# A change to a kernel

A Trainium2 kernel in raw Bass. Each change is traced through the code before it is run; then its result is given, and at the end why.

## The inputs

From the reference program:

~~~python
D_MODEL = 1024
BATCH = 1
SEQ = 256
DEPTH = 2
N_A_LAYERS = DEPTH // 2
N_B_LAYERS = DEPTH - N_A_LAYERS
EPS = 1e-6
NEG_INF = -1e30
GDN_QK_HEADS = 8
GDN_V_HEADS = 16
GDN_HEAD_DIM = 128
GDN_QK_DIM = GDN_QK_HEADS * GDN_HEAD_DIM
GDN_V_DIM = GDN_V_HEADS * GDN_HEAD_DIM
GDN_CONV_DIM = 2 * GDN_QK_DIM + GDN_V_DIM
GDN_IN_DIM = GDN_CONV_DIM + GDN_V_DIM + 2 * GDN_V_HEADS
GDN_CONV_WIDTH = 4
GDN_CHUNK = 64
SWA_Q_HEADS = 16
SWA_KV_HEADS = 4
SWA_GROUP = SWA_Q_HEADS // SWA_KV_HEADS
SWA_HEAD_DIM = 64
SWA_WINDOW = 128
SWA_BLOCK = 128
REL_BUCKETS = 32
REL_MAX_DISTANCE = 128
D_FF = 2816
FFN_CONV_WIDTH = 3
DEPTH_2 = 1
CHUNK = 64
Q_BLOCK = 128
GLA_HEADS = 4
GLA_DK = 128
GLA_DV = 256
GLA_LOWRANK = 16
GLA_GATE_TEMP = 16.0
MLA_HEADS = 8
MLA_Q_LORA = 384
MLA_KV_LORA = 256
MLA_NOPE = 128
MLA_ROPE = 64
MLA_V = 128
ROPE_THETA = 10000.0
D_FF_2 = ((8 * D_MODEL // 3 + 255) // 256) * 256
NORM_EPS = 1e-6
D_IN = sum(IN_SPLITS)
GLA_WIDTH = GLA_HEADS * GLA_DV
def setup_inputs(seed=0):
    out = dict(first_inputs(seed))
    for name, value in second_inputs(seed + 1).items():
        if name != "x":
            out[name + "_2"] = value
    return out
def setup_inputs(seed=0):
    import zlib
    import numpy as np
    out = dict(_drawn_inputs(seed))
    spreads = {}
    factors = {'kv_norm_w': 6.245,
     'b_norm_w': 8.0,
     'b_sinks': 15.092,
     'gla_norm_2': 27.816,
     'q_norm_2': 8.0,
     'kv_norm_2': 8.0,
     'b_gate_2': 8.0,
     'post_mix_norm_2': 3.307,
     'pre_ffn_norm_2': 3.408,
     'post_ffn_norm_2': 49.477,
     'b_a2_2': 3.87}
    for name, (base, spread) in spreads.items():
        noise = np.random.default_rng([zlib.crc32(name.encode()), seed]).standard_normal(out[name].shape)
        drawn = base * np.exp(spread * noise) if base else spread * noise
        out[name] = jnp.asarray(drawn.astype(out[name].dtype))
    for name, factor in factors.items():
        out[name] = (out[name] * factor).astype(out[name].dtype)
    return out
~~~

## The kernel

This version passes the check below. Parts that the changes do not touch are left out, as marked.

~~~python
from contextlib import ExitStack
import numpy as np
import concourse.bass as bass
from concourse import mybir
F32 = mybir.dt.float32
F32R = mybir.dt.float32r
I32 = mybir.dt.int32
ALU = mybir.AluOpType
ACT = mybir.ActivationFunctionType
AX = mybir.AxisListType
P = 128
SEQ, NT = 256, 2
D, KD = 1024, 8
UNIT = 1024
RING = 6
EPS = 1e-6
BIG = 1e30
# ... lines 18 to 20 left out
FF, NF = 2816, 22
AH, AHD = 16, 64
GH, GDV = 4, 256
# ... lines 24 to 34 left out
UNITS = _n
# ... lines 36 to 43 left out
NCOLS = _n
# ... lines 45 to 58 left out
def build(nc, x, stream, cols, tabs, rows, w_a2, rel_table, positions, out, band_scratch):
    with ExitStack() as ctx:
# ... lines 61 to 64 left out
        def sems(stage, names):
            return Named(**{n: sem(f"{stage}_{n}") for n in names.split()})
        raw = sb("raw", [P, RING, UNIT])
        whi = sb("whi", [P, RING, UNIT], F32R)
        wlo = sb("wlo", [P, RING, UNIT], F32R)
        xpair = sb("xpair", [P, 16, 2 * SEQ], F32R)
        xhi, xlo = xpair[:, :, 0:SEQ], xpair[:, :, SEQ:2 * SEQ]
        fhi = sb("fhi", [P, 4, SEQ], F32R)
        flo = sb("flo", [P, 4, SEQ], F32R)
        rbc = sb("rbc", [P, SEQ])
        resid = sb("resid", [P, NT, D])
        scr = sb("scr", [P, NT, D])
        col = sb("col", [P, NCOLS])
# ... lines 78 to 80 left out
        small = sb("small", [P, 48])
        stat = sb("stat", [P, 72])
# ... lines 83 to 93 left out
        ps = [ctx.enter_context(nc.psum_tensor(f"bank{b}", [P, 512], F32)) for b in range(6)]
# ... lines 95 to 102 left out
        ident, ones, tri = tabv("ident"), tabv("ones"), tabv("tri")
        landed = [sem(f"landed{s}") for s in range(RING)]
        hi_ready, lo_ready, unit_done = sem("hi_ready"), sem("lo_ready"), sem("unit_done")
# ... lines 106 to 126 left out
        def three(out_ap, a_hi, a_lo, b_hi, b_lo, start, stop):
            nc.tensor.matmul(out_ap, a_hi, b_hi, start=start, stop=False)
            nc.tensor.matmul(out_ap, a_hi, b_lo, start=False, stop=False)
            return nc.tensor.matmul(out_ap, a_lo, b_hi, start=False, stop=stop)
# ... lines 131 to 136 left out
        def pairs_still(pe, n, bank, on_the_way=None, at=0):
# ... lines 138 to 161 left out
        def tokens_still(pe, n, banks, slots, width, ah, al, first, last, halves_first=False, bank_done=None):
# ... lines 163 to 177 left out
        def half_still(pe, n, h, slot, first, last=False):
# ... lines 179 to 194 left out
        dve_link = chain(nc.vector, "dve_chain")
        act_link = chain(nc.scalar, "act_chain")
        root_tmp = sb("root_tmp", [P, 32])
# ... lines 198 to 204 left out
        def inverse_root_of_one(dve, y, w, n, eps, tmp, done=None):
# ... lines 206 to 211 left out
        TURNS = {"a": [("a_norm", 0)], "ffn0": [("ffn0_norm", 0)], "b": [("kv_norm", 0), ("b_norm", 8)],
# ... lines 213 to 216 left out
        RAW = {"ffn0": 0, "b": 1, "ffn1": 2, "mix": 3, "ffn2": 4}
# ... lines 218 to 226 left out
        def keep_clock(pe, bank, n):
            for _ in range(n // 4):
                pe.matmul(bank[:], ident, tab[:, 0:512], start=True, stop=True)
            for _ in range(n % 4):
                pe.matmul(bank[:, 0:P], ident, ident, start=True, stop=True)
        def split_of(key, copy=0):
            return lambda k: TB[key].split + 8 * copy + k + 1
        def hi_of(act, key, copy, k):
            name, slot = TURNS[key][copy]
# ... lines 236 to 238 left out
            act.activation(xhi[:, slot + k, :], turn_bank(key, k // 2)[:, k % 2 * SEQ:k % 2 * SEQ + SEQ],
                           ACT.Copy, scale=weight_of(name, k)).then_inc(TR.hi, 1)
        def lo_of(dve, key, copy, k):
            name, slot = TURNS[key][copy]
            dve.wait_ge(TR.hi, split_of(key, copy)(k | 1))
            dve.scalar_tensor_tensor(xlo[:, slot + k, :], turn_bank(key, k // 2)[:, k % 2 * SEQ:k % 2 * SEQ + SEQ],
                                     weight_of(name, k), xhi[:, slot + k, :].bitcast(F32), ALU.mult,
                                     ALU.subtract).then_inc(TR.lo, 1)
        NORMS = {k: i for i, k in enumerate(["a", "ffn0", "b", "ffn1", "final", "mix", "post_mix",
                                             "ffn2", "post_ffn"])}
# ... lines 249 to 255 stand in the diff
        def square(act, key, i, src, junk):
            c = 8 * NORMS[key] + i
            act.activation(junk, src, ACT.Square, accum_out=stat[:, c:c + 1]).then_inc(squares, 1)
        def root_dve(dve, key, pad, done=None, first=None):
            b, n = 8 * NORMS[key], NORMS[key]
            y, w, tmp = root_of(key), pad[:, 0:2], pad[:, 2:4]
            dve.wait_ge(squares, 4 * n + 4)
            for t in range(NT):
                ins = dve.tensor_scalar(w[:, t:t + 1], stat[:, b + t:b + t + 1], stat[:, b + 2 + t:b + 3 + t],
                                        -0.5 / D, ALU.add, ALU.mult)
            dve_link(ins)
            if first is not None:
                for t in range(NT):
                    c = root_of(first)[:, t:t + 1]
                    ins = dve.tensor_scalar(w[:, t:t + 1], w[:, t:t + 1], c, c, ALU.mult, ALU.mult)
                dve_link(ins)
            dve_link(dve.tensor_scalar(w, w, -0.5 * EPS, None, ALU.add))
            dve_link(dve.tensor_scalar(y.bitcast(I32), w.bitcast(I32), -0.5,
# ... lines 274 to 283 left out
        def raw_act(act, key, norm, last, junk=scr, beside=None):
# ... lines 285 to 341 left out
        def half_both(pe, n, bank, t, k):
            pe.wait_ge(TR.lo, TB["ffn2"].split + 8 * t + k + 1)
            pe.wait_ge(lo_ready, n.u + 1)
            w, own, last = slice(k * P, k * P + P), slice(t * P, t * P + P), t == 1 and k == KD - 1
# ... lines 346 to 348 left out
        def halves_still(pe, units, outs):
# ... lines 350 to 356 left out
            for k in range(KD):
# ... lines 358 to 360 left out
                for n, o in zip(units, outs):
                    mm = half_both(pe, n, o, 1, k)
                    if k == KD - 1:
                        mm.then_inc(unit_done, 1)
        def half_root_dve(dve, key, t, pad):
            b, y, w, tmp = 8 * NORMS[key], root_of(key)[:, t:t + 1], pad[:, 0:1], pad[:, 1:2]
            dve.wait_ge(squares, 4 * NORMS[key] + 2 * t + 2)
            dve_link(dve.tensor_scalar(w, stat[:, b + t:b + t + 1], stat[:, b + 2 + t:b + 3 + t], -0.5 / D, ALU.add, ALU.mult))
            dve_link(dve.tensor_scalar(w, w, -0.5 * EPS, None, ALU.add))
            dve_link(dve.tensor_scalar(y.bitcast(I32), w.bitcast(I32), -0.5,
                                       float(0x5F3759DF - 0x400000 - 0x40000000), ALU.mult, ALU.add))
            for _ in range(3):
                dve_link(dve.scalar_tensor_tensor(tmp, w, y, y, ALU.mult, ALU.mult))
                dve_link(dve.scalar_tensor_tensor(y, tmp, 1.5, y, ALU.add, ALU.mult))
        def last_two_still(pe, units, slots, ah, al, order=BANKS, next_key=None):
            for i, (t, h, cols) in enumerate(order):
                if i == 3 and next_key:
                    turn_pair(pe, next_key, 0)
                    turn_pair(pe, next_key, 1)
                tok = slice(t * P, t * P + P)
                for n, slot in zip(units, slots):
                    pe.wait_ge(lo_ready, n.u + 1)
                    mm = three(ACC[t][h], ah[:, slot, tok], al[:, slot, tok], whi[:, n.s, cols], wlo[:, n.s, cols],
                               False, n is units[1])
                    if i == 3:
                        mm.then_inc(unit_done, 1)
                if i < 3:
                    mm.then_inc(RS.bank, 1)
        def two_still(pe, key, units, outs):
            pe.wait_ge(RS.added, 4 * RAW[key] + 3)
            for k in range(KD):
                if k in (2, 3):
                    turn_pair(pe, key, k)
                pe.wait_ge(TR.lo, split_of(key)(k))
                for n, o in zip(units, outs):
                    pe.wait_ge(lo_ready, n.u + 1)
                    w = slice(k * P, k * P + P)
                    if key == "b":
                        mm = three(o, whi[:, n.s, w], wlo[:, n.s, w], xhi[:, k, :], xlo[:, k, :], k == 0, k == KD - 1)
                    else:
                        mm = both(o, whi[:, n.s, w], wlo[:, n.s, w], k, k == 0, k == KD - 1)
                    if k == KD - 1:
                        mm.then_inc(unit_done, 1)
        def bcast_root(pe, key, norm, bank):
            pe.wait_ge(RS.root, RAW[key] + 1)
            for t in range(NT):
                mm = pe.matmul(bank[:, t * P:t * P + P], root_of(norm)[:, t:t + 1].broadcast_to([P, P]), ident,
                               start=True, stop=True)
            mm.then_inc(RS.bcast, 1)
        FS = sems("ffn", "low summed scaled first tap conv silu act hi lo")
# ... lines 411 to 419 left out
        ACC = [[ps[0][:], ps[1][:]], [ps[2][:], ps[3][:]]]
        def ffn_unit(f, j, i, what):
            b = BASE[f"ffn{f}"]
            if what == "down":
                return unit(b + (3 * j + 6 if j < NF - 5 else 2 * NF + j), 2 * i)
            half = 0 if what == "gate" else 1
            return unit(b + half + (2 * j if j < 2 else 3 * j - 2 if j < NF - 2 else 3 * j - 3 if j == NF - 2 else 3 * j - 4), 2 * i)
        FKEY = ("ffn0", "ffn1", "ffn2")
        def ffn_pe(pe, f, conv, next_key=None):
# ... lines 429 to 442 left out
            def down(j, i, first=False):
# ... lines 444 to 446 left out
            first_tile = [ffn_unit(f, 0, 0, what) for what in ("gate", "val")], [ffn_bank(0, 0), ffn_bank(0, 1)]
            if key == "ffn2":
# ... lines 449 to 453 left out
            pe.wait_ge(RS.copied, RAW[key] + 1)
            down(0, 0, first=True)
            with pe.Fori(0, 4) as i:
                for j in (3, 4, 5, 6):
                    up(j, i)
                    down(j - 2, i)
            up(19, 0)
            up(20, 0)
            up(21, 0)
            down(17, 0)
            down(18, 0)
            down(19, 0)
            pe.wait_ge(s.lo, before + NF)
            last_two_still(pe, [ffn_unit(f, j, 0, "down") for j in (NF - 2, NF - 1)], [(NF - 2) % 4, (NF - 1) % 4], fhi, flo,
                           BANKS if conv else HALVES, next_key)
        def ffn_act(act, f, conv, beside=None):
            s, before = FS, NF * f
            def low_part(j, i, half, n):
                act.wait_ge(unit_done, n.u + 1)
                if j >= 1:
                    act.wait_ge(s.summed, 2 * (before + j - 1 + 4 * i) + half + 1)
                act.activation(ffn_low[:, half, :], ffn_bank(j, half)[:, SEQ:2 * SEQ], ACT.Copy).then_inc(s.low, 1)
            def first_tap(j, i, half, dst):
                tile, src = j + 4 * i, ffn_bank(j, half)[:, 0:SEQ]
                act.wait_ge(s.scaled, 2 * (before + tile) + half + 1)
                if j >= 2:
                    act.wait_ge(s.act, before + tile - 1)
                if conv:
                    act.activation(dst[:, j % 2, :], src, ACT.Identity, bias=colv(f"bias{f}", tile + half * NF),
                                   scale=colv(f"conv{f}", 88 + tile + half * NF)).then_inc(s.first, 1)
                else:
                    act.activation(dst[:, j % 2, :], src, ACT.Silu).then_inc(s.silu, 1)
            def high_part(j, i):
                act.wait_ge(s.act, before + j + 4 * i + 1)
                if j >= 4:
                    act.wait_ge(unit_done, ffn_unit(f, j - 4, i, "down").u + 1)
                act.activation(fhi[:, j % 4, :], ffn_product(j), ACT.Copy).then_inc(s.hi, 1)
            def tile_of(j, i):
# ... lines 492 to 499 left out
                if conv:
                    first_tap(j, i, 1, ffn_v)
                    act.wait_ge(s.conv, 2 * (before + j + 4 * i) + 1)
# ... lines 503 to 566 left out
        CV = sems("conv", "root bcast root_copied scaled first conv silu square turned copied_k")
# ... lines 568 to 583 left out
        band = sb("band", [P, 384])
# ... lines 585 to 650 left out
        def qk_pe(pe):
# ... lines 652 to 657 left out
            mm.then_inc(unit_done, 1)
            for b in range(16):
                if b == 3:
                    pe.wait_ge(GT.copied, 1)
                if b >= 4:
                    pe.wait_ge(CV.conv, b - 3)
                if b == 0:
                    n = unit(BASE["qk"])
                    pe.wait_ge(FIRST.lo, 1)
                    for k in range(KD):
# ... lines 668 to 670 left out
                        mm = three(proj_bank(0)[:, 0:SEQ], whi[:, n.s, w], wlo[:, n.s, w], xhi[:, k, :], xlo[:, k, :],
                                   k == 0, k == KD - 1)
                    mm.then_inc(unit_done, 1)
                else:
                    weights_still(pe, unit(BASE["qk"] + b), [proj_bank(b)[:, 0:SEQ]], KD, 0)
                if b == 0:
                    pe.wait_ge(GT.copied, 1)
                    for t in range(NT):
                        mm = pe.transpose(ps[7][:, t * 32:t * 32 + 32], cba[0:32, t * P:t * P + P], ident[0:32, 0:32])
                    mm.then_inc(GT.ba, 1)
                    pe.wait_ge(CV.root, 1)
                    for t in range(NT):
                        mm = pe.matmul(ps[6][:, t * P:t * P + P], root_of("a")[:, t:t + 1].broadcast_to([P, P]), ident,
                                       start=True, stop=True)
                    mm.then_inc(CV.bcast, 1)
                if b == 6:
# ... lines 687 to 693 stand in the diff
                    pe.wait_ge(IN.band, 1)
                    pe.matmul(ps[7][:, 0:32], tri, gsc[:, G * 32:G * 32 + 32], start=True, stop=True)
                    pe.matmul(ps[7][:, 32:64], ones, gsc[:, G * 32:G * 32 + 32], start=True,
                              stop=True).then_inc(GT.cum, 1)
                if b == 3:
                    turn_block(pe, 0)
                if b >= 3:
                    turn_block(pe, b - 2)
        def conv_scaled(dve, b):
            dve.wait_ge(unit_done, (BASE["qk"] + b if b < 16 else BASE["v"] + b - 16) + 1)
            bank = proj_bank(b)[:, 0:SEQ]
            dve.tensor_tensor(bank, bank, rbc[:], ALU.mult).then_inc(CV.scaled, 1)
        def conv_first(act, b):
# ... lines 707 to 711 left out
            act.activation(cy[:, b % 2, :], proj_bank(b)[:, 0:SEQ], ACT.Copy,
                           scale=colv("conv_a", 96 + b)).then_inc(CV.first, 1)
        def conv_taps(dve, b):
# ... lines 715 to 722 left out
            ins.then_inc(CV.conv, 1)
# ... lines 724 to 732 left out
        def sum_squares(act, b):
            act.wait_ge(CV.turned, b + 1)
            for t in range(NT):
# ... lines 736 to 738 left out
                act.activation(csq, turn_bank_of(b)[:, t * P:t * P + P], ACT.Square,
                               accum_out=gsc[:, c:c + 1]).then_inc(CV.square, 1)
# ... lines 741 to 760 left out
        def scratch(bank, i, n=16):
            return bank[:, i * 32:i * 32 + n].rearrange("p (t g) -> p t g", t=NT)
        def key_roots(dve):
            w, tmp, rk = (scratch(ps[7], i) for i in (2, 3, 4))
# ... lines 765 to 774 left out
        def query_roots(dve):
            w, tmp = (scratch(ps[4], i) for i in range(2))
# ... lines 777 to 866 left out
        def z_act(act):
            act.wait_ge(GT.cum_copied, 1)
            def decays(g):
                act.wait_ge(DN.sums, g + 1)
                for i in range(4):
                    ins = act.activation(DA[:, 4 * g + i, :], ps[6 + g % 2][:, i * P:i * P + P], ACT.Exp,
                                         bias=scalar(NGC, i // 2, 2 * g + i % 2))
# ... lines 874 to 897 left out
            def silu_z(c, order=(0, 1)):
                for t in order:
                    act.activation(ZS[:, t, c * 512:c * 512 + 512], z_bank(c, t)[:], ACT.Silu,
                                   scale=root_of("a")[:, t:t + 1]).then_inc(DN.z_silu, 1)
            for u in range(3, 12):
                refill(act, BASE["z"] + u)
                if u == 4:
                    act.wait_ge(DN.w_made, 1)
                    act.activation(TN[0:32, :, 32:64], ones[0:32, 0:32].unsqueeze(1).broadcast_to([32, 32, 32]), ACT.Copy,
                                   scale=0.0).then_inc(DN.cleared, 1)
# ... lines 908 to 919 left out
        def solve_dve(dve):
# ... lines 921 to 944 left out
            for j in range(1, 31):
                n = 31 - j
                tmp = outer[:, 0:n * j].rearrange("p (a b) -> p a b", a=n)
# ... lines 948 to 1122 left out
        def delta_act(act):
            def first_values(g):
                act.wait_ge(DN.vn1p, g + 1)
                for i, dst in ((V1D, VN_STATE), (RK2B, VN_OUT)):
                    for r in range(2):
                        ins = act.activation(dst[:, r * P:r * P + P], ps[4][:, r * P:r * P + P], ACT.Copy,
                                             scale=scalar(i, 0, 2 * g + r))
# ... lines 1130 to 1135 left out
            def query_states(g):
                act.wait_ge(DN.r2, g + 1)
                for r in range(2):
                    ins = act.activation(S1[:, r * P:r * P + P], ps[6][:, SEQ + r * P:SEQ + r * P + P], ACT.Copy,
                                         scale=scalar(EGC, 1, 2 * g + r))
                ins.then_inc(DN.qs, 1)
            def second_values(g):
                act.wait_ge(DN.vn2p, g + 1)
                for r in range(2):
                    ins = act.activation(VN_OUT[:, r * P:r * P + P], ps[4][:, r * P:r * P + P], ACT.Copy,
                                         scale=scalar(RK2B, 1, 2 * g + r))
# ... lines 1147 to 1305 left out
        SW = sems("swa", "bias rows cleared copied copied_v")
# ... lines 1307 to 1392 left out
        def swa_act(act):
# ... lines 1394 to 1402 left out
            def exps(b):
                act.wait_ge(AT.maxed, b + 1)
                for r in range(2):
                    for t, own in enumerate((slice(0, P + 1), slice(P + 1, 386))):
                        ins = act.activation(SP[b % 2][:, r, own], SP[b % 2][:, r, own], ACT.Exp, scale=-1.0,
                                             bias=att(0, AH)[:, 2 * b + r, t:t + 1], accum_out=att(1, AH)[:, 2 * b + r, t:t + 1])
# ... lines 1409 to 1435 left out
        def swa_dve(dve):
# ... lines 1437 to 1446 left out
            def maxima(b):
# ... lines 1448 to 1450 left out
                for r in range(2):
                    for t, own in enumerate((slice(0, P + 1), slice(P + 1, 386))):
                        j = 2 * b + r
                        ins = dve.tensor_tensor_reduce(SP[b % 2][:, r, own], ps[4 + r][:, own],
                                                       bias_[:, j, t:t + (P + 1, SEQ + 1)[t]], 1.0, BIG, ALU.add, ALU.min,
                                                       accum_out=att(0, AH)[:, j, t:t + 1])
# ... lines 1457 to 1480 left out
        MX = sems("mix", "w_a2 row_gate row_post row_ffn copied fed la_made la_x la_ln la suffix decays kdec "
                  "c_squares c_ready c_turned c_hi c_lo gates_in sigmoid kv state o o_squares gated uq_copied up_copied "
                  "keys_turned roped ogla_bank ya_used omla_half mixed")
# ... lines 1484 to 1501 left out
        row_ffn, _t = carve(_t, D)
# ... lines 1503 to 1507 left out
        junk, _t = carve(0, NT, D)
# ... lines 1509 to 1512 left out
        OSQ, CSQ = att_stat[:, 32:48], att_stat[:, 64:72]
# ... lines 1514 to 1701 left out
        def block2_act(act):
# ... lines 1703 to 1729 left out
            for i, (src, width) in enumerate(((CQ, QL), (CKV, KVL))):
                for t in range(NT):
                    act.activation(LX[:, t, 0:width], src[:, t, :], ACT.Square,
                                   accum_out=CSQ[:, 2 * i + t:2 * i + t + 1]).then_inc(MX.c_squares, 1)
# ... lines 1734 to 1738 left out
            def chunk(c):
                name = CHUNKS[c]
                last = BASE[name[:-1]] + int(name[-1]) * 4 + 3
# ... lines 1742 to 1756 left out
            for t, h, cols in BANKS:
                act.activation(resid[:, t, cols], scr[:, t, cols], ACT.Copy,
                               scale=root_of("final")[:, t:t + 1]).then_inc(rescaled, 1)
# ... lines 1760 to 1765 left out
            for n, (bank, name, ks, slot) in enumerate(((4, "q_norm", (0, 1), 8), (5, "q_norm", (2,), 10),
                                                        (6, "kv2_norm", (0, 1), 11))):
                act.wait_ge(MX.c_turned, n + 1)
                for i, k in enumerate(ks):
                    act.activation(xhi[:, slot + i, :], ps[bank][:, i * SEQ:i * SEQ + SEQ], ACT.Copy,
                                   scale=colv(name, k)).then_inc(MX.c_hi, 1)
            chunk(4)
            def squares_of(t):
                act.wait_ge(MX.o, t + 1)
                for h in range(GH):
                    own = slice(h * GDV, h * GDV + GDV)
                    ins = act.activation(OG[:, t, own], ps[4 + h // 2][:, h % 2 * GDV:h % 2 * GDV + GDV], ACT.Square,
                                         accum_out=OSQ[:, t * GH + h:t * GH + h + 1])
# ... lines 1779 to 1843 left out
            def mixed_square(n):
                t, h, cols = HALVES[n]
                if n < 3:
                    act.wait_ge(RS.bank, 3 * RAW["ffn2"] + n + 1)
                else:
                    act.wait_ge(unit_done, BASE["ffn2"])
                b, c = 8 * NORMS["post_mix"], 2 * h + t
                act.activation(junk[:, t, cols], ACC[t][h], ACT.Square, accum_out=stat[:, b + c:b + c + 1]).then_inc(squares, 1)
            def added_square(n):
                t, h, cols = HALVES[n]
                act.wait_ge(RS.added, 4 * RAW["ffn2"] + n + 1)
                b, c = 8 * NORMS["ffn2"], 2 * h + t
                act.activation(scr[:, t, cols], resid[:, t, cols], ACT.Square, accum_out=stat[:, b + c:b + c + 1]).then_inc(squares, 1)
# ... lines 1857 to 1868 left out
            added_square(0)
            added_square(1)
            for k in range(KD):
                half_hi(act, 1, k)
            added_square(2)
            added_square(3)
            for k in (6, 7):
# ... lines 1876 to 1890 stand in the diff
            root_dve(dve, "mix", ps[7], first="final")
            dve.tensor_tensor(root_of("mix"), root_of("mix"), root_of("final"), ALU.mult).then_inc(RS.root, 1)
            dve.wait_ge(RS.copied, RAW["mix"] + 1)
            dve.wait_ge(unit_done, BASE["x"] + 1)
            dve.tensor_tensor(XB, ps[4][:, 0:SEQ], rbc[:], ALU.mult).then_inc(MX.fed, 1)
            for h in range(GH):
                dve.wait_ge(unit_done, BASE["gq"] + h + 1)
                dve.scalar_tensor_tensor(GQT[:, h, :], ps[(5, 6, 0, 1)[h]][:, 0:SEQ], float(P) ** -0.5, rbc[:],
# ... lines 1899 to 1914 left out
            dve.wait_ge(MX.copied, 6)
            dve.tensor_tensor(GK, GK, LX, ALU.mult).then_inc(MX.kdec, 1)
            dve.wait_ge(IN.sin, 2)
# ... lines 1918 to 1957 left out
            def gated(t):
                y, w, tmp = OSQ[:, 8 + t * GH:8 + t * GH + GH], ps[7][:, 0:GH], ps[7][:, GH:2 * GH]
# ... lines 1960 to 2041 left out
            for half in range(2):
# ... lines 2043 to 2051 left out
                for t in range(NT):
                    dve.tensor_tensor(GA[:, t, cols], GA[:, t, cols], ACC[t][half], ALU.add).then_inc(MX.mixed, 1)
# ... lines 2054 to 2056 left out
            def weighted(n):
                t, h, cols = HALVES[n]
                dve.wait_ge(squares, 4 * NORMS["post_mix"] + n + 1)
                dve_link(dve.tensor_tensor(ACC[t][h], ACC[t][h], row_post[:, cols], ALU.mult))
            def add_scaled(n):
                t, h, cols = HALVES[n]
                x = resid[:, t, cols]
                dve.scalar_tensor_tensor(x, ACC[t][h], root_of("post_mix")[:, t:t + 1], x, ALU.mult, ALU.add).then_inc(RS.added, 1)
            weighted(0)
            half_root_dve(dve, "post_mix", 0, ps[4])
            add_scaled(0)
            weighted(1)
# ... lines 2069 to 2071 left out
            weighted(2)
            half_root_dve(dve, "post_mix", 1, ps[0])
            add_scaled(2)
            weighted(3)
            add_scaled(3)
            for k in range(KD):
                half_lo(dve, 1, k)
            root_dve(dve, "ffn2", ps[1], RS.root)
            ffn_dve(dve, 2, False)
            dve.wait_ge(MX.row_ffn, 16)
# ... lines 2082 to 2120 stand in the diff
        posi = area[:, _o:_o + SEQ].bitcast(I32)
        H0, H1 = slice(0, 512), slice(512, D)
        def load_start(sp):
            sp.dma_start(resid[:, 0, :], x[0:P, :]).then_inc(IN.x0, 16)
            sp.dma_start(resid[:, 1, H0], x[P:SEQ, H0]).then_inc(IN.x1, 16)
            sp.dma_start(raw[:, 0, 0:BA], stream[0][:, 0:BA]).then_inc(landed[0], 16)
            sp.dma_start(resid[:, 1, H1], x[P:SEQ, H1]).then_inc(IN.x1_rest, 16)
            load_unit(sp, unit(1))
            sp.dma_start(col[:], cols).then_inc(IN.cols, 16)
            load_unit(sp, unit(2))
            load_unit(sp, unit(3))
            sp.dma_start(tab[:, P:NTABS], tabs[:, P:NTABS]).then_inc(IN.tabs, 16)
            load_unit(sp, unit(4))
            load_unit(sp, unit(5))
        def load_parameters(act):
            act.dma_start(tab[:, 0:P], tabs[:, 0:P]).then_inc(IN.ident, 16)
            act.dma_start(first_col[:], cols[:, COL["a_norm"]:COL["a_norm"] + KD]).then_inc(IN.a_norm, 16)
            act.dma_start(small[:], rows["small"].broadcast_to([P, 48])).then_inc(IN.small, 16)
            act.dma_start(rel[0:32, :], rel_table).then_inc(IN.rel, 16)
        def band_out(act):
            act.wait_ge(IN.band, 1)
            act.dma_start(band_scratch, band[0:16, :].unsqueeze(1).broadcast_to([16, P, 384])).then_inc(IN.band_out, 16)
        def rope_act(act):
            for n, dst in enumerate((sinT, cosT)):
                act.wait_ge(IN.angle, n + 1)
                act.activation(dst[:], dst[:], ACT.Sin).then_inc(IN.sin, 1)
        def start_pe(pe):
            pe.wait_ge(IN.warm, 1)
            for _ in range(WARM):
                pe.matmul(ps[3][:, 0:384], band[:, 0:P], band[:], start=True, stop=True)
            pe.wait_ge(IN.ident, 16)
# ... lines 2152 to 2154 left out
            for k in range(KD):
                if k % 4 == 0:
                    pe.wait_ge((IN.x1, IN.x1_rest)[k // 4], 16)
                pe.transpose(ps[k][:, P:SEQ], resid[:, 1, k * P:k * P + P], ident).then_inc(TR.turned, 1)
        def start_act(act):
            load_parameters(act)
            act.wait_ge(IN.warm, 2)
            act.preload_act_table_set("natural_log_exp_and_others")
            act.wait_ge(landed[0], 16)
            act.activation(whi[:, 0, 0:BA], raw[:, 0, 0:BA], ACT.Copy).then_inc(hi_ready, 1)
            act.wait_ge(IN.a_norm, 16)
            for k in range(KD):
                act.wait_ge(TR.turned, k + 1)
                act.activation(xhi[:, k, :], ps[k][:, 0:SEQ], ACT.Copy, scale=first_col[:, k:k + 1]).then_inc(TR.hi, 1)
            act.wait_ge(landed[1], 16)
            act.activation(whi[:, 1, H0], raw[:, 1, H0], ACT.Copy).then_inc(FIRST.hi, 1)
            act.activation(whi[:, 1, H1], raw[:, 1, H1], ACT.Copy).then_inc(hi_ready, 1)
            round_unit(act, unit(2))
            act.wait_ge(IN.x1, 16)
            square(act, "a", 1, resid[:, 1, H0], scr[:, 1, H0])
            act.wait_ge(IN.x1_rest, 16)
            square(act, "a", 3, resid[:, 1, H1], scr[:, 1, H1])
            round_unit(act, unit(3))
            act.wait_ge(IN.small, 16)
            act.activation(small[:, 16:32], small[:, 16:32], ACT.Exp).then_inc(GT.rates, 1)
            gates_copy(act)
            round_unit(act, unit(4))
            act.wait_ge(CV.bcast, 1)
            act.activation(rbc[:], ps[6][:, 0:SEQ], ACT.Copy).then_inc(CV.root_copied, 1)
# ... lines 2184 to 2191 stand in the diff
            for n, cols_ in ((0, H0), (2, H1)):
                dve.tensor_tensor_reduce(scr[:, 0, cols_], resid[:, 0, cols_], resid[:, 0, cols_], 1.0, 0.0, ALU.mult, ALU.add,
                                         accum_out=stat[:, n:n + 1]).then_inc(squares, 1)
            dve.wait_ge(IN.a_norm, 16)
            for k in range(KD):
                dve.wait_ge(TR.hi, k + 1)
                dve.scalar_tensor_tensor(xlo[:, k, :], ps[k][:, 0:SEQ], first_col[:, k:k + 1], xhi[:, k, :].bitcast(F32),
                                         ALU.mult, ALU.subtract).then_inc(TR.lo, 1)
            dve.wait_ge(FIRST.hi, 1)
            dve.tensor_tensor(wlo[:, 1, H0], raw[:, 1, H0], whi[:, 1, H0].bitcast(F32), ALU.subtract).then_inc(FIRST.lo, 1)
            dve.wait_ge(TR.lo, 6)
            root_dve(dve, "a", ps[5], CV.root)
# ... lines 2204 to 2206 left out
            dve.tensor_tensor(col[:, c:c + 8], col[:, c:c + 8], col[:, COL["final_col"]:COL["final_col"] + 8],
                              ALU.mult)
        def rope_angles(dve):
# ... lines 2210 to 2213 left out
            dve.wait_ge(IN.pos, 16)
            dve_link(dve.tensor_copy(ang, posi))
            dve_link(dve.tensor_scalar(ang, ang, colv("inv_freq"), None, ALU.mult))
            for dst, quarter in ((sinT, 0.0), (cosT, 0.25)):
                dve_link(dve.tensor_scalar(first, ang, float(0.5 / np.pi), quarter, ALU.mult, ALU.add))
# ... lines 2219 to 2223 left out
                dve.tensor_scalar(dst[:], rest, -limit, None, ALU.max).then_inc(IN.angle, 1)
                dve.wait_ge(IN.angle, 1 if quarter == 0.0 else 2)
        out_done = sem("out_done")
        block = ctx.enter_context(nc.Block())
        @block.sync
        def _(sp):
            load_start(sp)
            with sp.Fori(1, UNITS // RING) as i:
                for k in range(RING):
# ... lines 2233 to 2243 stand in the diff
        def _(pool):
            ahead = BASE["cq"] + RING - 2
            own = ahead // RING
            pool.wait_ge(lo_ready, 1)
            pool.wait_ge(hi_ready, 2)
            pool.wait_ge(FIRST.lo, 1)
            pool.tensor_tensor(wlo[:, 1, H1], raw[:, 1, H1], whi[:, 1, H1].bitcast(F32), ALU.subtract).then_inc(lo_ready, 1)
# ... lines 2251 to 2258 left out
            for n, (t, h, cols) in enumerate(BANKS):
                pool.wait_ge(RS.added, 4 * RAW["mix"] + n + 1)
                pool.tensor_tensor(scr[:, t, cols], resid[:, t, cols], row_final[:, cols], ALU.mult).then_inc(RS.weighted, 1)
            for k in range(ahead, (own + 1) * RING):
                rest_of_unit(pool, unit(k))
            with pool.Fori(own + 1, UNITS // RING) as i:
                for k in range(RING):
# ... lines 2266 to 2274 stand in the diff
            qk_act(act)
            band_out(act)
            z_act(act)
            delta_act(act)
            raw_act(act, "ffn0", "ffn0", BASE["ffn0"] - 1)
            copy_root(act, "ffn0", ps[1][:, 0:SEQ])
            ffn_act(act, 0, True, lambda tile: swa_load(act, tile))
# ... lines 2282 to 2319 left out
def t5_buckets(dist):
    n = np.maximum(dist, 0)
    nf = np.maximum(n, 1).astype(np.float32)
    scale = np.float32(np.log(128 / 16))
# ... lines 2324 to 2352 left out
def lay_out(a):
# ... lines 2354 to 2365 left out
    up, down = f["ffn_w_up"], f["ffn_w_down"]
# ... lines 2367 to 2402 left out
    cols = np.concatenate([c[name].astype(np.float32) for name, _ in COLS], 1)
# ... lines 2404 to 2424 left out
~~~

## The check

Each version is built for the chip and then run in the instruction-level simulator with its race detector on. The run must end, and the outputs must be finite and agree with the reference within bounds. A version can fail by a data race, a semaphore race, a deadlock, NaN or inf, wrong values, a read of memory that it has not written, or a refusal by the build. The simulator fills memory that was never written with NaN and refuses most reads of bytes that still belong to an earlier tile.

## Change 1, to the kernel above

~~~diff
--- before.py
+++ after.py
@@ -249,7 +249,8 @@
         squares, rescaled = sem("squares"), sem("rescaled")
         HALVES = [(t, h, slice(h * 512, h * 512 + 512)) for t in range(NT) for h in range(2)]
         BANKS = [(t, h, slice(h * 512, h * 512 + 512)) for h in range(2) for t in range(NT)]
-        RS = sems("resid", "bank added weighted root bcast copied shrunk finished")
+        RS = sems("resid", "bank added weighted root bcast copied lifted finished")
+        END = sems("end", "sqrt")
         def root_of(key):
             b = 8 * NORMS[key]
             return stat[:, b + 4:b + 6]
@@ -687,7 +688,7 @@
                     pe.wait_ge(GT.g, 1)
                     pe.wait_ge(IN.tabs, 16)
                     pe.wait_ge(IN.rel, 16)
-                    pe.wait_ge(IN.rel_row, 1)
+                    pe.wait_ge(IN.warm, 3)
                     pe.matmul(ps[7][0:16, 128:128 + BANDX], rel[0:33, :], tabv("buckets")[0:33, 0:BANDX], start=True,
                               stop=True).then_inc(IN.band_ps, 1)
                 if b == 8:
@@ -1876,15 +1877,42 @@
                 refill(act, BASE["w2"] + k)
             copy_root(act, "ffn2", ps[1][:, 0:SEQ])
             ffn_act(act, 2, False)
-            for n, (t, h, cols) in enumerate(HALVES):
+            act.preload_act_table_set("sqrt_and_others")
+            b = 8 * NORMS["post_ffn"]
+            mean = root_tmp[:, 24:26]
+            def bank_square(n):
+                t, h, cols = HALVES[n]
                 if n < 3:
                     act.wait_ge(RS.bank, 3 * RAW["ffn2"] + 4 + n)
                 else:
                     act.wait_ge(unit_done, UNITS)
                 square(act, "post_ffn", n, ACC[t][h], junk[:, t, cols])
+            def lift(h):
+                act.activation(scr[:, 0, h * 512:h * 512 + 512], ACC[0][h], ACT.Copy).then_inc(RS.lifted, 1)
+            def mean_part(i, n, bias):
+                act.wait_ge(squares, 4 * NORMS["post_ffn"] + n + 1)
+                act_link(act.activation(mean[:, i:i + 1], stat[:, b + n:b + n + 1], ACT.Identity, bias=bias, scale=1.0 / D))
+            def square_root(t, n, i):
+                act.wait_ge(squares, 4 * NORMS["post_ffn"] + 2 * t + 2)
+                act.activation(ps[5 + t][:, 0:1], stat[:, b + n:b + n + 1], ACT.Sqrt, bias=mean[:, i:i + 1],
+                               scale=1.0 / D).then_inc(END.sqrt, 1)
+            bank_square(0)
+            lift(0)
+            mean_part(0, 0, root_tmp[:, 31:32])
+            bank_square(1)
+            square_root(0, 1, 0)
+            lift(1)
+            bank_square(2)
+            mean_part(1, 2, root_tmp[:, 31:32])
+            bank_square(3)
+            square_root(1, 3, 1)
             act.wait_ge(RS.root, RAW["ffn2"] + 2)
-            for t, h, cols in HALVES[:2]:
-                act.activation(scr[:, t, cols], ACC[t][h], ACT.Copy, scale=root_of("post_ffn")[:, t:t + 1]).then_inc(RS.shrunk, 1)
+            for h in range(2):
+                cols = slice(h * 512, h * 512 + 512)
+                act.wait_ge(RS.weighted, 4 + h + 1)
+                act.activation(scr[:, 0, cols], scr[:, 0, cols], ACT.Copy, scale=root_of("post_ffn")[:, 0:1]).then_inc(RS.lifted, 1)
+            act.wait_ge(rescaled, 6)
+            act.dma_start(out[P:SEQ, 512:D], resid[:, 1, 512:D]).then_inc(out_done, 16)
         def block2_dve(dve):
             raw_dve(dve, "mix", BASE["cq"] - 1)
             root_dve(dve, "final", ps[7])
@@ -2082,39 +2110,39 @@
             base = 8 * NORMS["post_ffn"]
             def in_place(n):
                 t, h, cols = HALVES[n]
-                dve.wait_ge(squares, 4 * NORMS["post_ffn"] + n + 1)
-                dve_link(dve.tensor_tensor(ACC[t][h], ACC[t][h], row_ffn[:, cols], ALU.mult))
-            def first_half(t):
-                dve.wait_ge(squares, 4 * NORMS["post_ffn"] + 2 * t + 1)
-                dve_link(dve.tensor_scalar(ps[4][:, t:t + 1], stat[:, base + 2 * t:base + 2 * t + 1], -0.5 / D, -0.5 * EPS,
-                                           ALU.mult, ALU.add))
+                return dve.tensor_tensor(ACC[t][h], ACC[t][h], row_ffn[:, cols], ALU.mult)
+            def mean_in(t, n, col):
+                w = ps[4][:, t:t + 1]
+                dve.wait_ge(squares, 4 * NORMS["post_ffn"] + n)
+                c = stat[:, base + col:base + col + 1]
+                if n % 2:
+                    dve_link(dve.tensor_scalar(w, c, -0.5 / D, -0.5 * EPS, ALU.mult, ALU.add))
+                else:
+                    dve_link(dve.scalar_tensor_tensor(w, c, -0.5 / D, w, ALU.mult, ALU.add))
             def root_of_rows(t):
-                y, w, tmp = stat[:, base + 4 + t:base + 5 + t], ps[4][:, t:t + 1], ps[4][:, 2 + t:3 + t]
-                dve.wait_ge(squares, 4 * NORMS["post_ffn"] + 2 * t + 2)
-                dve_link(dve.scalar_tensor_tensor(w, stat[:, base + 2 * t + 1:base + 2 * t + 2], -0.5 / D, w, ALU.mult, ALU.add))
-                dve_link(dve.tensor_scalar(y.bitcast(I32), w.bitcast(I32), -0.5,
-                                           float(0x5F3759DF - 0x400000 - 0x40000000), ALU.mult, ALU.add))
-                for i in range(3):
+                y, w, tmp = root_of("post_ffn")[:, t:t + 1], ps[4][:, t:t + 1], ps[4][:, 2 + t:3 + t]
+                dve.wait_ge(END.sqrt, t + 1)
+                dve_link(dve.reciprocal(y, ps[5 + t][:, 0:1]))
+                for i in range(2):
                     dve_link(dve.scalar_tensor_tensor(tmp, w, y, y, ALU.mult, ALU.mult))
                     ins = dve.scalar_tensor_tensor(y, tmp, 1.5, y, ALU.add, ALU.mult)
-                    if t or i < 2:
+                    if i == 0:
                         dve_link(ins)
-                    else:
-                        ins.then_inc(RS.root, 1)
-            first_half(0)
-            in_place(0)
-            in_place(1)
+                ins.then_inc(RS.root, 1)
+            mean_in(0, 1, 0)
+            mean_in(0, 2, 1)
             root_of_rows(0)
-            first_half(1)
-            in_place(2)
+            mean_in(1, 3, 2)
+            dve_link(in_place(2))
+            mean_in(1, 4, 3)
             root_of_rows(1)
-            for n in (2, 3):
-                t, h, cols = HALVES[n]
-                if n == 3:
-                    in_place(3)
-                dve.scalar_tensor_tensor(resid[:, t, cols], ACC[t][h], root_of("post_ffn")[:, t:t + 1], resid[:, t, cols],
+            dve_link(in_place(3))
+            dve.wait_ge(RS.root, RAW["ffn2"] + 3)
+            for h in range(2):
+                cols = slice(h * 512, h * 512 + 512)
+                dve.scalar_tensor_tensor(resid[:, 1, cols], ACC[1][h], root_of("post_ffn")[:, 1:2], resid[:, 1, cols],
                                          ALU.mult, ALU.add).then_inc(rescaled, 1)
-        IN = sems("in", "tabs ident a_norm cols small pos rel x0 x1 x1_rest band_ps band band_out sin warm rel_row angle")
+        IN = sems("in", "tabs ident a_norm cols small pos rel x0 x1 x1_rest band_ps band band_out sin warm angle")
         rel = sb("rel", [P, 16])
         first_col = sb("first_col", [P, KD])
         turns, _o = carve(12800, SEQ)
@@ -2184,8 +2212,9 @@
             gates_act(act)
         def start_dve(dve):
             dve.memset(band[:], 0.0).then_inc(IN.warm, 1)
-            dve.memset(root_tmp[:], 0.0).then_inc(IN.warm, 1)
-            dve.memset(rel[32:33, :], -BIG).then_inc(IN.rel_row, 1)
+            dve.memset(root_tmp[:, 31:32], EPS)
+            dve.memset(root_tmp[:, 0:31], 0.0).then_inc(IN.warm, 1)
+            dve.memset(rel[32:33, :], -BIG).then_inc(IN.warm, 1)
             dve.wait_ge(hi_ready, 1)
             dve.tensor_tensor(wlo[:, 0, 0:BA], raw[:, 0, 0:BA], whi[:, 0, 0:BA].bitcast(F32), ALU.subtract).then_inc(lo_ready, 1)
             dve.wait_ge(IN.x0, 16)
@@ -2233,11 +2262,11 @@
                     load_unit(sp, unit(k, i))
             for k in range(UNITS // RING * RING, UNITS):
                 load_unit(sp, unit(k))
-            for n, (t, h, cols) in enumerate(HALVES):
-                if t == 0:
-                    sp.wait_ge(RS.finished, n + 1)
+            for n, (t, h, cols) in enumerate((HALVES[0], HALVES[2], HALVES[1])):
+                if t:
+                    sp.wait_ge(rescaled, 5)
                 else:
-                    sp.wait_ge(rescaled, 4 + n - 1)
+                    sp.wait_ge(RS.finished, h + 1)
                 sp.dma_start(out[t * P:t * P + P, cols], resid[:, t, cols]).then_inc(out_done, 16)
             sp.wait_ge(out_done, 16 * len(HALVES))
         @block.gpsimd
@@ -2266,9 +2295,15 @@
                     rest_of_unit(pool, unit(k, i))
             for k in range(UNITS // RING * RING, UNITS):
                 rest_of_unit(pool, unit(k))
-            for n, (t, h, cols) in enumerate(HALVES[:2]):
-                pool.wait_ge(RS.shrunk, n + 1)
-                pool.tensor_tensor(resid[:, t, cols], resid[:, t, cols], scr[:, t, cols], ALU.add).then_inc(RS.finished, 1)
+            pool.wait_ge(MX.row_ffn, 16)
+            for h in range(2):
+                cols = slice(h * 512, h * 512 + 512)
+                pool.wait_ge(RS.lifted, h + 1)
+                pool.tensor_tensor(scr[:, 0, cols], scr[:, 0, cols], row_ffn[:, cols], ALU.mult).then_inc(RS.weighted, 1)
+            for h in range(2):
+                cols = slice(h * 512, h * 512 + 512)
+                pool.wait_ge(RS.lifted, 2 + h + 1)
+                pool.tensor_tensor(resid[:, 0, cols], resid[:, 0, cols], scr[:, 0, cols], ALU.add).then_inc(RS.finished, 1)
         @block.scalar
         def _(act):
             start_act(act)
~~~

### Trace

1. The diff, in order.
 - `RS` renames `shrunk` to `lifted`; `END.sqrt` is new.
 - PE's band matmul waits `IN.warm` 3 instead of `IN.rel_row` 1.
 - The ACT tail gains a table preload, `bank_square`, `lift` (banks 0, 1 to `scr[:, 0]`), `mean_part` (`root_tmp[:, 24:26]`), `square_root` (banks 5, 6), an in-place rescale of `scr[:, 0]`, and a DMA of `out[P:SEQ, 512:D]`.
 - The DVE tail has `mean_in` on bank 4, a reciprocal from bank 5 or 6, two Newton steps, and `in_place` for n = 2, 3 only.
 - `start_dve` sets `root_tmp[:, 31:32]` to EPS and 0:31 to zero; the rel row increments `IN.warm`.
 - SP stores three blocks.
 - Pool multiplies `scr[:, 0]` by `row_ffn`, then adds it into `resid[:, 0]`.

2. `IN.warm`. The increments are band (1), `root_tmp[:, 0:31]` (2) and the rel row (3), all from DVE in program order. The PSUM page of the Trainium skill calls the VectorE queue strict FIFO. The waits are PE 1, ACT 2 and PE 3. Can PE's wait for 3 be met without the rel row? The third increment is that memset, so it cannot. The EPS memset has no increment, but the following memset on the same FIFO has one, and ACT waits 2 before anything else of note. It writes column 31 and the next writes 0 to 30, so they are disjoint and all 32 columns are still filled.

3. Does anything else write `root_tmp[:, 31:32]` or `[:, 24:26]`, or need a zero in column 31? The printed code passes `ps` scratch to `root_dve` and `half_root_dve`. Lines 198 to 204, just after the allocation, are left out. No printed line touches those columns, so this remains an unseen item.

4. Semaphore bases at the end. `RAW["ffn2"]` is 4 and `NORMS["post_ffn"]` is 8.
 - `RS.bank`: `bank_square` waits 16, 17, 18, as before, then `unit_done` UNITS for the last.
 - `squares`: base 32; the four squares bring it to 33, 34, 35, 36.
 - `RS.root`: 5 after `root_dve(dve, "ffn2", ps[1], RS.root)`; `root_of_rows(0)` makes 6 and `root_of_rows(1)` makes 7. ACT waits 6 and DVE waits 7.
 - `RS.weighted`: the mix loop over `BANKS` gives 4; the new Pool multiplies give 5 and 6, and ACT waits 5 and 6.
 - `rescaled`: 4 from the ACT loop over `BANKS`; DVE makes 5 and 6. SP waits 5, ACT waits 6. These match the old thresholds 5 and 6.

5. ACT order: square 0, lift 0, mean 0, square 1, sqrt 0, lift 1, square 2, mean 1, square 3, sqrt 1. Mean 0 waits 33 and reads `stat[64]`, whose writer made 33. Sqrt 0 waits 34 and reads `stat[65]` with bias `mean[:, 0:1]`; the mean went through `act_link`, which orders it. Mean 1 waits 35 and reads `stat[66]`; sqrt 1 waits 36 and reads `stat[67]`. `lift` has no wait of its own, but `bank_square(h)` before it on ACT waited for the same bank.

6. Arithmetic. Mean is s0/D + EPS; the root is sqrt(s1/D + s0/D + EPS). DVE's w is -0.5·s0/D - 0.5·EPS, then plus -0.5·s1/D. The parity test in `mean_in` takes n = 1, 3 as the first form and n = 2, 4 as the second, with columns 0, 2 and 1, 3. The reciprocal gives the seed, and y·(1.5 + w·y·y) is the right Newton step. The ScalarE page measures sqrt at up to 58 ULP on [1, 2), so two steps suffice. That page puts copy and identity in every set, and the back end puts in a load where one is needed, so the preload does not decide values.

7. DVE dependencies. `mean_in`, the reciprocal, both tmp writes and the first y update are linked. The second y update of row 0 is not, but carries `RS.root`. Does the next DVE work touch its output? `mean_in(1, 3, 2)` writes `ps[4][:, 1:2]`; row 0 uses columns 0 and 2. Row 1 uses columns 1 and 3 and `stat[69]`. The final combination waits `RS.root` 7, covering row 1's y, and both in-place products are linked. This closes.

8. PSUM banks. The skill makes any two engines on one bank and quadrant a collision.
 - Bank 0: ACT square 0 and lift 0; DVE no longer touches it. Bank 1 likewise.
 - Bank 2: DVE's `in_place(2)` follows `mean_in(1, 3, 2)`, which waits 35, so ACT's square 2 has finished; ACT does not read it again.
 - Bank 3: `in_place(3)` follows the wait for 36.
 - Bank 4: DVE alone. Banks 5 and 6: ACT writes one column, DVE reads after `END.sqrt` 1 or 2.
 Could FFN work remain in banks 5 or 6? PE waits `s.lo` for before + NF ahead of `last_two_still`; its matmuls there produce the `RS.bank` count ACT waited for. PE's up matmuls precede those in order, and DVE's low parts of all tiles are behind `s.lo`. ACT's high parts are earlier on ACT. Nothing in the printed tail of PE writes 5 or 6.

9. Legality. Sqrt writes fp32 to PSUM. `in_place` has one PSUM input, the second `mean_in` form takes `stat` in SBUF and w in PSUM, and the Newton steps take w or tmp as the only PSUM tensor. Pool's operands are `scr`, `row_ffn` and `resid`, all in SBUF.

10. `scr[:, 0]`, half 0: ACT lift (lifted 1), Pool multiply (weighted 5), ACT scale (waits weighted 5, lifted 3), Pool add (waits lifted 3, finished 1). Half 1: lifted 2, weighted 6, lifted 4, finished 2. Can lifted 2 be mistaken for a second-pass increment? ACT is FIFO and both lifts precede the scales, so it cannot. The earlier `scr` user, `added_square`, is ACT too, and DVE waited for its `squares` in `root_dve` ahead of the FFN matmuls that lead to `lifted`. Pool's mix writes to `scr` are earlier on Pool's own stream, and ACT waited for their `RS.weighted` counts in `weighted_square`, ahead of the `lifted` that Pool now waits for. Pool waits `MX.row_ffn` 16 for its new read. Its earlier readers of `resid[:, 0]` lie before the FFN matmuls that lead to `lifted`.

11. Value of row 0: acc · row_ffn · root + resid, as before. Row 1 is the same on DVE.

12. Cycles. DVE row 0 needs sqrt 1 and DVE row 1 sqrt 2; both are issued by ACT before its wait for root 6. ACT's scales need Pool's multiplies, which need only lifts 1 and 2 and the row DMA. ACT's final wait of `rescaled` 6 needs only DVE. There is no cycle.

13. Outputs. SP stores (0, H0) after finished 1, (1, H0) after rescaled 5, (0, H1) after finished 2. ACT stores (1, H1) after rescaled 6. Four blocks cover `out`. `out_done` gets 3·16 + 16 = 64, and the only wait is for 64, the full total, so the DMA page's warning about partial counts on a shared semaphore is not met.

14. Names. `shrunk` and `rel_row` have no remaining printed use; `act_link`, `root_tmp` and `junk` exist in enclosing scope. `b` in `block2_act` is not rebound after the helpers. The semaphore count is unchanged: one added, one removed.

15. Forecast: a pass. The riskiest new access is ACT's write of banks 5 and 6, closed by `pe.wait_ge(s.lo, before + NF)` ahead of the matmuls that raise `RS.bank`. The remaining doubt is the unseen use of `root_tmp` columns 24, 25 and 31.

Verdict before the run: it passes the check (chance of passing: 83 in 100).

### Result

The version passed the check. It also gave the right result on a Trainium2 chip.

## Why change 1 passed

A near version failed with a data race:

~~~text
PsumBankConflict: PSUM bank conflict (core 0): Activation READ(bank3) and the earlier PE WRITE(bank3) both use PSUM bank 3, partitions 0-31, and nothing orders them: the earlier instruction is PE instruction #6490 and engine Activation is only synchronized with PE instructions through #6484.
Prior Instruction I-9544 :  PE Matmult out=[dt.float32@bank3_set+256:[[512, 128], [1, 256]]] in=[dt.float32r@whi_set+3840:[[6144, 128], [1, 256]], dt.float32r@flo_set+384:[[1024, 128], [1, 128]]] start_tensor_calc=False stop_tensor_calc=True tile_size=(128, 128) tile_position=(0, 0)  update:S[resid_bank]++1
[cut]
~~~

From that version to this one (the hunks that bear on the fault; 2 others are left out):

~~~diff
--- before.py
+++ after.py
@@ -376,6 +376,4 @@
         def last_two_still(pe, units, slots, ah, al, order=BANKS, next_key=None):
             for i, (t, h, cols) in enumerate(order):
-                if i == 3 and not next_key:
-                    break
                 if i == 3 and next_key:
                     turn_pair(pe, next_key, 0)
@@ -390,11 +388,4 @@
                 if i < 3:
                     mm.then_inc(RS.bank, 1)
-        def last_bank_by_quarters(pe, units, slots, ah, al):
-            for c in range(2):
-                cols = slice(512 + 256 * c, 768 + 256 * c)
-                for n, slot in zip(units, slots):
-                    mm = three(ACC[1][1][:, 256 * c:256 * c + 256], ah[:, slot, P:SEQ], al[:, slot, P:SEQ], whi[:, n.s, cols],
-                               wlo[:, n.s, cols], False, c == 1 and n is units[1])
-                mm.then_inc(RS.bank, 1)
         def two_still(pe, key, units, outs):
             pe.wait_ge(RS.added, 4 * RAW[key] + 3)
@@ -475,8 +466,6 @@
             down(19, 0)
             pe.wait_ge(s.lo, before + NF)
-            last = [ffn_unit(f, j, 0, "down") for j in (NF - 2, NF - 1)], [(NF - 2) % 4, (NF - 1) % 4], fhi, flo
-            last_two_still(pe, *last, BANKS if conv else HALVES, next_key)
-            if key == "ffn2":
-                last_bank_by_quarters(pe, *last)
+            last_two_still(pe, [ffn_unit(f, j, 0, "down") for j in (NF - 2, NF - 1)], [(NF - 2) % 4, (NF - 1) % 4], fhi, flo,
+                           BANKS if conv else HALVES, next_key)
         def ffn_act(act, f, conv, beside=None):
             s, before = FS, NF * f
@@ -1891,8 +1880,11 @@
             act.preload_act_table_set("sqrt_and_others")
             b = 8 * NORMS["post_ffn"]
-            mean = root_tmp[:, 24:27]
+            mean = root_tmp[:, 24:26]
             def bank_square(n):
                 t, h, cols = HALVES[n]
-                act.wait_ge(RS.bank, 3 * RAW["ffn2"] + 4 + n)
+                if n < 3:
+                    act.wait_ge(RS.bank, 3 * RAW["ffn2"] + 4 + n)
+                else:
+                    act.wait_ge(unit_done, UNITS)
                 square(act, "post_ffn", n, ACC[t][h], junk[:, t, cols])
             def lift(h):
@@ -1901,11 +1893,6 @@
                 act.wait_ge(squares, 4 * NORMS["post_ffn"] + n + 1)
                 act_link(act.activation(mean[:, i:i + 1], stat[:, b + n:b + n + 1], ACT.Identity, bias=bias, scale=1.0 / D))
-            def quarter_square(c):
-                act.wait_ge(RS.bank, 3 * RAW["ffn2"] + 7 + c)
-                n = b + (3, 6)[c]
-                act.activation(junk[:, 1, 512 + 256 * c:768 + 256 * c], ACC[1][1][:, 256 * c:256 * c + 256], ACT.Square,
-                               accum_out=stat[:, n:n + 1]).then_inc(squares, 1)
             def square_root(t, n, i):
-                act.wait_ge(squares, 4 * NORMS["post_ffn"] + (2, 5)[t])
+                act.wait_ge(squares, 4 * NORMS["post_ffn"] + 2 * t + 2)
                 act.activation(ps[5 + t][:, 0:1], stat[:, b + n:b + n + 1], ACT.Sqrt, bias=mean[:, i:i + 1],
                                scale=1.0 / D).then_inc(END.sqrt, 1)
@@ -1918,8 +1905,6 @@
             bank_square(2)
             mean_part(1, 2, root_tmp[:, 31:32])
-            quarter_square(0)
-            mean_part(2, 3, mean[:, 1:2])
-            quarter_square(1)
-            square_root(1, 6, 2)
+            bank_square(3)
+            square_root(1, 3, 1)
             act.wait_ge(RS.root, RAW["ffn2"] + 2)
             for h in range(2):
~~~

The tail could most easily have broken at bank 3, the last accumulator to finish. PE ends it with three matmuls for each of two units, and `mm.then_inc(unit_done, 1)` at `i == 3` follows each unit's part. ACT reads the bank in `bank_square(3)`, which first runs `act.wait_ge(unit_done, UNITS)`, so no write to the bank is left. DVE's `in_place(3)` comes after `squares` 36.

The near version split that bank. `last_bank_by_quarters` raised `RS.bank` after each group of 256 columns, and `quarter_square(0)` waited for 3·4 + 7 = 19, which is the first group only. PE was then free to write columns 256 to 511 of bank 3 while ACT read columns 0 to 255.

The message shows this. The PE write is at `bank3_set+256` and raises `resid_bank`. ACT was synchronized through #6484, and #6490 is six matmuls later, exactly one group of two units by three. The message does not print the reader, but `quarter_square(0)` is the one printed ACT read of bank 3 that waits for the first group alone.

The deciding rule is in the message and on the PSUM skill page: two engines must be kept apart by bank and quadrant, even at disjoint columns.

The trace in hindsight. The forecast was right. Step 8 carries most of it, with the counts of step 4, which give `unit_done` UNITS before the last square. Step 8 tests bank 3 only between ACT and DVE; the PE to ACT pair, where the near version broke, rests on that one line of step 4 and is never tested as a collision. 

Step 3 rested on left-out lines for columns 24, 25 and 31 of `root_tmp`. Step 8 rested on the unprinted bank choice of the FFN for banks 5 and 6. The pass shows no fault from either in the simulator, and the right result on the chip agrees.

To carry over. When a kernel's tail has one engine read a PSUM bank that PE is finishing, check that the reader's wait covers PE's last write to the whole bank and quadrant. An increment after only some of its columns is not enough.
